# A change to a kernel

A Trainium2 kernel in Tile. Each change is traced through the code before it is run; then its result is given, and at the end why.

## The inputs

From the reference program:

~~~python
D_MODEL = 1024
BATCH = 1
SEQ = 256
DEPTH = 2
N_A_LAYERS = DEPTH // 2
N_B_LAYERS = DEPTH - N_A_LAYERS
A_CHUNK = 128
A_GROUPS = 8
A_WIDTH = 2 * D_MODEL
A_GROUP_DIM = A_WIDTH // A_GROUPS
B_HEADS = 16
B_HEAD_DIM = D_MODEL // B_HEADS
B_BLOCK = 256
B_TOPK = 3
B_QCHUNK = 32
N_EXPERTS = 64
TOP_K = 8
N_GROUPS = 8
TOPK_GROUPS = 4
EXPERT_DIM = 256
SHARED_DIM = 256
ROUTED_SCALE = 2.5
MOE_ROW_BLOCK = 128
RMS_EPS = 1e-6
LN_EPS = 1e-5
NEG_INF = -1e30
kernel_name = 'hybrid_gmlp_moba_moe_yoco'
_drawn_inputs = setup_inputs
def setup_inputs(seed: int = 0) -> dict:
    key = jax.random.key(seed)
    ks = jax.random.split(key, 32)
    f32 = jnp.float32
    def nrm(k, shape, s):
        return jax.random.normal(k, shape, f32) * s
    D = D_MODEL
    return {
        'x': nrm(ks[0], (BATCH, SEQ, D), 1.0),
        'c': nrm(ks[1], (BATCH, D), 1.0),
        'ada_w': nrm(ks[2], (DEPTH, D, 6 * D), 0.2 * D ** -0.5),
        'ada_b': nrm(ks[3], (DEPTH, 6 * D), 0.02),
        'norm_mix': 1.0 + nrm(ks[4], (DEPTH, D), 0.02),
        'norm_ffn': 1.0 + nrm(ks[5], (DEPTH, D), 0.02),
        'a_w_in': nrm(ks[6], (N_A_LAYERS, D, 2 * A_WIDTH), D ** -0.5),
        'a_b_in': nrm(ks[7], (N_A_LAYERS, 2 * A_WIDTH), 0.02),
        'a_ln_g': 1.0 + nrm(ks[8], (N_A_LAYERS, A_WIDTH), 0.02),
        'a_ln_b': nrm(ks[9], (N_A_LAYERS, A_WIDTH), 0.02),
        'a_w_s': nrm(ks[10], (N_A_LAYERS, A_GROUPS, A_CHUNK, A_CHUNK), 0.5 * A_CHUNK ** -0.5),
        'a_b_s': 1.0 + nrm(ks[11], (N_A_LAYERS, A_GROUPS, A_CHUNK), 0.02),
        'a_w_out': nrm(ks[12], (N_A_LAYERS, A_WIDTH, D), A_WIDTH ** -0.5),
        'kv_norm': 1.0 + nrm(ks[13], (D,), 0.02),
        'kv_ada_w': nrm(ks[14], (D, 2 * D), 0.2 * D ** -0.5),
        'kv_ada_b': nrm(ks[15], (2 * D,), 0.02),
        'kv_w_k': nrm(ks[16], (D, D), D ** -0.5),
        'kv_w_v': nrm(ks[17], (D, D), D ** -0.5),
        'b_w_q': nrm(ks[18], (N_B_LAYERS, D, D), D ** -0.5),
        'b_w_o': nrm(ks[19], (N_B_LAYERS, D, D), D ** -0.5),
        'moe_router': nrm(ks[20], (DEPTH, D, N_EXPERTS), D ** -0.5),
        'moe_bias': nrm(ks[21], (DEPTH, N_EXPERTS), 0.01),
        'moe_w_gate': nrm(ks[22], (DEPTH, N_EXPERTS, D, EXPERT_DIM), D ** -0.5),
        'moe_w_up': nrm(ks[23], (DEPTH, N_EXPERTS, D, EXPERT_DIM), D ** -0.5),
        'moe_w_down': nrm(ks[24], (DEPTH, N_EXPERTS, EXPERT_DIM, D), EXPERT_DIM ** -0.5),
        'sh_w_gate': nrm(ks[25], (DEPTH, D, SHARED_DIM), D ** -0.5),
        'sh_w_up': nrm(ks[26], (DEPTH, D, SHARED_DIM), D ** -0.5),
        'sh_w_down': nrm(ks[27], (DEPTH, SHARED_DIM, D), SHARED_DIM ** -0.5),
        'final_norm': 1.0 + nrm(ks[28], (D,), 0.02),
    }
def setup_inputs(seed=0):
    import zlib
    import numpy as np
    out = dict(_drawn_inputs(seed))
    spreads = {}
    factors = {'norm_mix': 8.0,
     'norm_ffn': 3.374,
     'a_b_in': 8.0,
     'a_ln_g': 8.0,
     'a_ln_b': 8.0,
     'a_b_s': 8.0,
     'kv_norm': 8.0,
     'kv_ada_w': 3.145,
     'kv_ada_b': 8.0,
     'final_norm': 2.739}
    for name, (base, spread) in spreads.items():
        noise = np.random.default_rng([zlib.crc32(name.encode()), seed]).standard_normal(out[name].shape)
        drawn = base * np.exp(spread * noise) if base else spread * noise
        out[name] = __import__('jax').numpy.asarray(drawn.astype(out[name].dtype))
    for name, factor in factors.items():
        out[name] = (out[name] * factor).astype(out[name].dtype)
    return out
~~~

## The kernel

This version passes the check below. Parts that the changes do not touch are left out, as marked.

~~~python
from contextlib import ExitStack, nullcontext
import concourse.bass as bass
import concourse.tile as tile
from concourse import mybir
from concourse.bass import ds
from concourse._compat import with_exitstack
F32 = mybir.dt.float32
F32R = mybir.dt.float32r
BF16 = mybir.dt.bfloat16
I32 = mybir.dt.int32
AF = mybir.ActivationFunctionType
ALU = mybir.AluOpType
AX = mybir.AxisListType
P = 128
D = 1024
KT = 8
NE = 64
NJ = 96
RMS_EPS = 1e-6
LN_EPS = 1e-5
STATIC = 2
CAPS = [96] * STATIC + [160, 128, 128, 128] + [96] * 6 + [64] * 17
# ... lines 23 to 34 stand in the diff
BEGIN1 = [(k, ("A", NA + i)) for i, k in enumerate(STEPS1)]
LEAD = 6
# ... lines 37 to 43 stand in the diff
    59, 13, 29, 61, 2, 35, 19, 40, 9, 24, 39, 60, 53, 5, 38, 14, 49, 12, 48, 3, 55, 33, 54, 58, 10, 31, 16,
    22, 57, 42, 4, 47, 18, 37, 17, 62, 34,
]
def _plan():
    units = []
# ... lines 49 to 51 left out
    for k in ORDER:
# ... lines 53 to 57 left out
        while c - base >= 64:
            blocks.append([(k, base, 64)])
            base += 64
        if c - base:
            if pend is None:
                pend = (k, base, 32)
            else:
                blocks.append([pend, (k, base, 32)])
                pend = None
    if pend is not None:
        blocks.append([pend, None])
    for blk in blocks:
# ... lines 70 to 72 left out
        else:
            for s in blk:
                units.append((s[0], s[1]) if s else (NE + 1, 0))
    while len(units) % 8:
        units.append((NE + 1, 0))
# ... lines 78 to 82 left out
def _loads(l):
    last = {}
    for b, blk in enumerate(BLOCKS):
# ... lines 86 to 88 left out
    items = [("e", k) for k in list(range(STATIC)) + [k for k in ORDER if k >= STATIC]]
    for i in reversed(range(NA if l == 0 else 0)):
        items.insert(AMONG[i][0], ("A", i, AMONG[i][1]))
    free = [(-9, 0)] * NOWN + [(-1, 1)] * 2 + [(2 * SHARED_AT - 1, 1)] + [(-2, 1)] * (SLOTS - NOWN - 3)
    own = []
# ... lines 94 to 101 left out
def _tab():
    import numpy as np
    cols = []
    at = 0
    def add(name, a):
        nonlocal at
        a = np.broadcast_to(np.asarray(a, np.float32), (P, np.shape(a)[-1]))
        _TAB[name] = (at, a.shape[1])
        at += a.shape[1]
        cols.append(a)
# ... lines 112 to 122 left out
    key = np.where(e < STATIC, (NE - e) * 32768, NE - 1 - e)
# ... lines 124 to 129 left out
PK = {"c": (0, 8), "bu": (8, 16), "lng": (24, 16), "nmix0": (40, 8), "nffn0": (48, 8),
      "nmix1": (56, 8), "nffn1": (64, 8), "kvn": (72, 8),
      "adab0": (80, 48), "adab1": (128, 48), "kvab": (176, 16)}
NPK = 192
@with_exitstack
def tile_model(ctx: ExitStack, tc: tile.TileContext, A: dict, out: bass.AP):
    nc = tc.nc
    pin = set()
    class Ordered:
        def __init__(self, eng):
            self.eng = eng
# ... lines 141 to 149 left out
    V, S, G, T = (Ordered(e) for e in engines)
    cst = ctx.enter_context(tc.tile_pool(name="cst", bufs=1))
    wp = ctx.enter_context(tc.tile_pool(name="wp", bufs=1))
    big = ctx.enter_context(tc.tile_pool(name="big", bufs=5))
    sb = ctx.enter_context(tc.tile_pool(name="sb", bufs=1))
    ps = ctx.enter_context(tc.tile_pool(name="ps", bufs=4, space=bass.MemoryType.PSUM))
# ... lines 156 to 159 left out
    def b8(shape=(P, KT, 256), dt=F32):
        return big.tile(list(shape), dt, tag="b8", name=nm("b8"))
    def s2(shape, dt=F32):
        return sb.tile(list(shape), dt, tag="s2", name=nm("s2"), bufs=6)
    def h1(shape, dt=F32):
        return sb.tile(list(shape), dt, tag="h1", name=nm("h1"), bufs=5)
    def sm(shape, dt=F32, tag="sm", bufs=5):
        return sb.tile(list(shape), dt, tag=tag, name=nm(tag), bufs=bufs)
    def g4(shape, dt=F32):
        return sb.tile(list(shape), dt, tag="g4", name=nm("g4"), bufs=2)
    def wk(shape=(P, 512), dt=F32):
        return ps.tile(list(shape), dt, tag="wk", name=nm("wk"), bufs=4)
    def ac(shape):
        return ps.tile(list(shape), F32, tag="acc", name=nm("acc"), bufs=4)
    def accs():
        return [ps.tile([P, 512], F32, tag="acc", name=nm("acc"), bufs=4) for _ in range(4)]
    issued = []
    def after(back=1):
        return tc.issue_after(issued[-back]) if len(issued) >= back else nullcontext()
# ... lines 179 to 186 stand in the diff
        return t
    def low(t, src, eng=None):
        (eng or V).tensor_tensor(t[:, 1], src, t[:, 0], ALU.subtract)
    def mm3(out, lhs, rhs, start, stop):
        T.matmul(out, lhs[0], rhs[0], start=start, stop=False, skip_group_check=True)
        T.matmul(out, lhs[0], rhs[1], start=False, stop=False, skip_group_check=True)
        T.matmul(out, lhs[1], rhs[0], start=False, stop=stop, skip_group_check=True)
    pk = cst.tile([P, NPK], F32, name="pk")
    nc.sync.dma_start(pk, A["pk"])
    xt = cst.tile([P, 2, D], F32, name="xt")
    tab = cst.tile([P, NTAB], F32, name="tab")
# ... lines 198 to 200 left out
    def pkc(name):
        a, n = PK[name]
        return pk[:, a:a + n]
    onesf = cst.tile([P, P], F32, name="onesf")
# ... lines 205 to 210 stand in the diff
    V.tensor_copy(identb, ident)
    onesb = cst.tile([P, P], BF16, name="onesb")
    G.memset(onesb, 1.0)
    c64b = cst.tile([P, NE], BF16, name="c64b")
    G.memset(c64b, 64.0)
    tri = cst.tile([P, P], BF16, name="tri")
    G.affine_select(tri, onesb, [[1, P]], ALU.is_ge, 0.0, base=0, channel_multiplier=-1)
    tris = cst.tile([NE, NE], BF16, name="tris")
    G.affine_select(tris, onesb[0:NE, 0:NE], [[1, NE]], ALU.is_gt, 0.0, base=0, channel_multiplier=-1)
    mhalf = cst.tile([P, 2], F32, name="mhalf")
    G.memset(mhalf, -0.5)
    pidxb = cst.tile([NE, 1], BF16, name="pidxb")
    G.iota(pidxb, [[0, 1]], base=0, channel_multiplier=1, allow_small_or_imprecise_dtypes=True)
    cs = cst.tile([P, KT], F32, name="cs")
    S.activation(cs, pkc("c"), AF.Silu)
    def along(cols):
        p = wk((P, P * len(cols)))
        for i, c in enumerate(cols):
# ... lines 229 to 250 stand in the diff
            for j in range(4):
# ... lines 252 to 300 stand in the diff
        return a
    def pieces(x):
        return [x[:, q // 2, 512 * (q % 2):512 * (q % 2) + 512] for q in range(4)]
    def rstd_of(xs, junk):
# ... lines 305 to 312 left out
        V.scalar_tensor_tensor(ms[:, 0:1], mv[:, 0:1], mv[:, 0:1], mv[:, 1:2], ALU.mult, ALU.add)
        V.scalar_tensor_tensor(ms[:, 1:2], ss[:, 0:1], 1.0, ss[:, 1:2], ALU.mult, ALU.add)
        V.tensor_scalar(ms[:, 1:2], ms[:, 1:2], 1.0 / D, None, ALU.mult)
        V.tensor_scalar(ms, ms, RMS_EPS, None, ALU.add)
        r = sm([P, 2], tag="t1", bufs=8)
        G.tensor_tensor(r, ms, mhalf, ALU.pow)
        return r
    def transposed(rt, tags=("wk",) * 4):
        o = []
        for c2 in range(KT // 2):
            pt = ps.tile([P, 2, 256], F32, tag=tags[c2], name=nm(tags[c2]), bufs=4)
            for cc in range(2):
                for tt in range(2):
                    c = 2 * c2 + cc
                    T.transpose(pt[:, cc, tt * P:(tt + 1) * P], rt[:, tt, c * P:(c + 1) * P], ident)
            o.append(pt)
        return o
    class Feat:
        def __init__(self, w, q, src, ep):
            self.w, self.q, self.src, self.ep_ = w, q, src, ep
        def part(self):
            return self.w[:, :, self.q * P:(self.q + 1) * P]
        def mm(self):
            self.p = wk((P, 256))
            for k in range(KT):
                mm3(self.p, [self.h[:, 0, k, :], self.h[:, 1, k, :]], [self.src[0][:, k, :], self.src[1][:, k, :]],
                    k == 0, k == KT - 1)
        def ep(self):
            self.ep_(self.p)
    class Tok:
        def __init__(self, w, kh, src, ep, prev=None):
            self.w, self.kh, self.src, self.ep_, self.prev, self.p = w, kh, src, ep, prev, None
            self.joint = False
        def part(self):
            return self.w[:, 4 * self.kh:4 * self.kh + 4, :]
        def mm(self, ks=range(4)):
            if self.p is None:
                self.p = self.prev.p if self.prev else [ac((P, 256)) for _ in range(2)]
            for tt in range(2):
                for k in ks:
                    kk = 4 * self.kh + k
                    c = slice(tt * P, (tt + 1) * P)
                    mm3(self.p[tt], [self.src[0][:, kk, c], self.src[1][:, kk, c]],
                        [self.h[:, 0, k, :], self.h[:, 1, k, :]], kk == 0 and not (self.joint and tt), kk == KT - 1)
# ... lines 357 to 363 left out
            f.h = high(f.part(), pool)
        if 0 <= k + LA - 1 < len(steps):
            f = steps[k + LA - 1]
            low(f.h, f.part())
# ... lines 368 to 381 stand in the diff
                    active.remove(f)
        for e, t in ((S, ts), (V, tv), (T, tp)):
            credit[e] = min(credit[e], 0) + t
            for f in active:
                while credit[e] > 0 and f.ops[e] and not (e is S and f.left(T)):
# ... lines 387 to 394 stand in the diff
                if not (e is S and f.left(T)):
                    for _, op in f.ops[e]:
# ... lines 397 to 409 stand in the diff
        settled.clear()
# ... lines 411 to 420 stand in the diff
            tmp = [s2((P, 512)) for _ in qs]
            for q, t in zip(qs, tmp):
                V.tensor_tensor(t, acc[q], g[:, 512 * (q % 2):512 * (q % 2) + 512], ALU.mult)
            for q, t in zip(qs, tmp):
                V.tensor_tensor(xs[q], xs[q], t, ALU.add)
    def warm(n):
        junk = wk((P, P))
        for _ in range(n):
            T.matmul(junk, ident, onesf, start=True, stop=True)
    def router(l):
        w = s2((P, KT, NE))
        nc.sync.dma_start(w, A["router"][l].rearrange("p (k e) -> p k e", k=KT))
        eb = sm([P, NE], tag="eb", bufs=1)
        nc.sync.dma_start(eb, A["ebias"][l:l + 1, :].to_broadcast([P, NE]))
        return [w, eb]
    def weigh(l, rw):
        w = rw[0]
        a = scale_of(adaT[l][:, 24:32], pkc(f"nffn{l}"), f"sc2_{l}")
        pc = wk((NE, 1))
        for k in range(KT):
            T.matmul(pc, w[:, k, :], adaT[l][:, 16 + k:17 + k], start=(k == 0), stop=(k == KT - 1))
        col = sm([NE, 1], tag="col", bufs=1)
        S.copy(col, pc)
        dg = sm([NE, NE], tag="dg", bufs=1)
        V.tensor_scalar(dg, ident[0:NE, 0:NE], col, None, ALU.mult)
        yield
        pb = wk((P, NE))
        T.matmul(pb, onesf[0:NE, :], dg, start=True, stop=True)
        cb = sm([P, NE], tag="cb", bufs=1)
        S.copy(cb, pb)
        V.tensor_tensor(w, w, a.unsqueeze(2).to_broadcast([P, KT, NE]), ALU.mult)
        rw += (a, cb)
    def expert(src, own=(None,) * 3):
        return [load(src[:, 2048 * q:2048 * q + 2048], (4, 4, 2)[q], own[q]) for q in range(3)]
    def moe(l, own, rw, first, rest):
        def om(shape, dt=F32, tag="sm", bufs=5):
            return own.tile(list(shape), dt, tag=tag, name=nm(tag), bufs=bufs)
# ... lines 458 to 461 left out
        sh2 = adaT[l][:, 16:24]
        items = list(LOADS[l][0])
        pools = [own if m else None for m in LOADS[l][1]]
        def pool_of(n):
            o = pools[:n]
            del pools[:n]
            return o
        first += [expert(A["wexp"][l * NE + items.pop(0)[1]], pool_of(3)) for _ in range(STATIC)]
# ... lines 470 to 476 left out
        def turn(eng, *cs):
            for c in cs:
                pt = wk((P, 2, 256))
# ... lines 480 to 519 left out
        S.activation(sc, lg, AF.Tanh, scale=0.5)
# ... lines 521 to 573 left out
        V.scalar_tensor_tensor(cm.rearrange("p t (g i) -> p t g i", i=8),
                               gr.unsqueeze(3).to_broadcast([P, 2, 8, 8]), -2.0e38,
# ... lines 576 to 584 left out
        pc = wk((P, 2, NE))
# ... lines 586 to 588 left out
        pn = wk((NE, NE + 2))
# ... lines 590 to 593 left out
        slot = om([P, 2, NE], BF16, tag="slot", bufs=1)
        V.tensor_tensor(slot, pc, sel, ALU.mult)
        keyr = om([NE, NE])
        V.tensor_tensor(keyr, pn[:, 0:NE], tb("key", NE), ALU.add)
# ... lines 598 to 600 left out
        V.tensor_scalar(cnt, pn[:, NE:NE + 1], 1.0 / 64.0, None, ALU.mult)
        rank = om([NE, 1], tag="rank", bufs=1)
        jk = om([NE, NE])
        V.tensor_scalar(jk, keyr, keyc, 0.0, ALU.is_gt, ALU.add, accum_out=rank)
        pr = om([NE, NE], BF16, tag="pr", bufs=1)
        V.tensor_scalar(pr, tb("iota", NE)[:, 0:NE], rank, None, ALU.is_equal)
        po = wk((1, NE))
        T.matmul(po, pidxb, pr, start=True, stop=True)
        order = om([1, NE], I32, tag="order", bufs=1)
        V.tensor_copy(order, po)
        settle()
        close()
        pst = wk((NE, 256))
        for tt in range(2):
# ... lines 615 to 624 stand in the diff
        V.tensor_scalar(puf, tb("rk", NE), rank, None, ALU.is_equal)
        pub = om([NE, NU], BF16, tag="pub", bufs=1)
        V.tensor_copy(pub, puf)
        wsel = om([P, 2, NE])
        wsum = om([P, 2], tag="t1", bufs=8)
        for tt in range(2):
            V.scalar_tensor_tensor(wsel[:, tt, :], cr[:, tt, :], -2.5e38, sc[:, tt, :], ALU.is_lt, ALU.mult,
# ... lines 632 to 634 left out
        for tt in range(2):
            V.tensor_scalar(wsel[:, tt, :], wsel[:, tt, :], wrec[:, tt:tt + 1], 2.5, ALU.mult, ALU.mult)
        ready = all(f.dst is None for f in active)
        if ready:
            gates()
        psu = wk((P, 2, NU))
# ... lines 641 to 643 left out
        close()
        shared_up(4)
        pgt = wk((NE, 256))
        for tt in range(2):
# ... lines 648 to 659 stand in the diff
        gu = om([P, 2, NU, 2], F32R, tag="gu", bufs=1)
        V.tensor_copy(gu[:, :, :, 0], pgu)
        V.tensor_tensor(gu[:, :, :, 1], pgu, gu[:, :, :, 0], ALU.subtract)
        shared_up(12)
        slotU = om([P, 2, NU], tag="slotU", bufs=1)
        V.tensor_tensor(slotU, psu, tb("base").unsqueeze(1).to_broadcast([P, 2, NU]), ALU.subtract)
        weights = dict(enumerate(first[1:]))
        due = []
        def get_w(k):
# ... lines 669 to 675 stand in the diff
                with after(3):
                    e = nc.sync.value_load(order[0:1, kk:kk + 1], min_val=0, max_val=NE - 1)
                weights[kk] = expert(A["wexp"][ds(e + l * NE, 1)].rearrange("o p n -> p (o n)"), pool_of(3))
            return weights[k]
        groups = {}
        def prep(g):
            u0 = 8 * g
            oh = s2((P, 2, 256), F32R)
            V.tensor_tensor(oh.rearrange("p t (u i) -> p t u i", i=32),
                            slotU[:, :, u0:u0 + 8].unsqueeze(3).to_broadcast([P, 2, 8, 32]),
                            tb("iota")[:, 1:33].unsqueeze(1).unsqueeze(1).to_broadcast([P, 2, 8, 32]), ALU.is_equal)
            pu = om([NE, 8, 32], BF16, tag="pu", bufs=2)
            V.tensor_scalar(pu, tb("rk", NE)[:, u0:u0 + 8].unsqueeze(2).to_broadcast([NE, 8, 32]),
                            rank, None, ALU.is_equal)
            groups[g] = [oh, pu, None, b8()]
        def share(g):
            u0 = 8 * g
            oh = groups[g][0]
            pw = wk((P, 2, 8))
# ... lines 695 to 700 left out
            V.tensor_tensor(wm, pw, tb("wmask").unsqueeze(1).to_broadcast([P, 2, 8]), ALU.mult)
# ... lines 702 to 707 left out
        def gather(g, c):
            oh, pu, ws, hg = groups[g]
            pg = wk((P, 2, 256))
            for cc in range(2):
                d = 2 * c + cc
                n = 0
                for tt in range(2):
                    for half in (rh, rl):
                        T.matmul(pg[:, cc, :], half[:, tt, d * P:(d + 1) * P], oh[:, tt, :], start=(n == 0), stop=(n == 3))
                        n += 1
            V.tensor_scalar(hg[:, 2 * c, :], pg[:, 0, :], sc2[:, 2 * c:2 * c + 1], sh2[:, 2 * c:2 * c + 1], ALU.mult, ALU.add)
            S.activation(hg[:, 2 * c + 1, :], pg[:, 1, :], AF.Identity, bias=sh2[:, 2 * c + 1:2 * c + 2],
                         scale=sc2[:, 2 * c + 1:2 * c + 2])
        def gate_up(hsrc, segs):
            pg = wk((P, 256))
            for k in range(KT):
# ... lines 724 to 734 left out
        def flip(hd):
            pt = wk((P, 2, 64))
# ... lines 737 to 789 left out
        def overflow():
# ... lines 791 to 815 left out
            V.tensor_scalar(tj, tj, 64.0, capc, ALU.mult, ALU.add)
            V.tensor_tensor(bmj, tj, ohj, ALU.mult)
# ... lines 818 to 820 left out
            pe = wk((1, NJ))
# ... lines 822 to 824 left out
        def run():
            ht, ys, sts, segs = {}, {}, {}, {}
            i0, _ = _TAB["idx"]
            def finish(b):
                return down(ht.pop(b), segs.pop(b))
            for b in range(nblk + 2):
# ... lines 831 to 836 left out
                if b < nblk:
                    segs[b] = segs_of(b)
                    hg = groups[g][3]
                    pg = gate_up(lambda k, a0, a1: hg[:, k, j * 64 + a0:j * 64 + a1], segs[b])
                    hd = act(pg, groups[g][2][64:128, j // 2, j % 2:j % 2 + 1])
                if 2 <= b < nblk:
                    scatter(sts.pop(b - 2), ys.pop(b - 2))
                if j == 1 and g + 1 < ng:
                    share(g + 1)
                if b == nblk - 1:
                    ht[b] = flip(hd)
                    scatter(sts.pop(b - 1), ys.pop(b - 1))
                if b == nblk or b >= 1 and not late:
                    y = finish(b - 1)
                if b == nblk + 1:
                    warm(10)
                    scatter(sts.pop(b - 2), ys.pop(b - 2))
# ... lines 854 to 859 left out
                if b == nblk or b >= 1 and not late:
                    ys[b - 1] = halves(y)
                if b < nblk:
                    sts[b] = placed(pp, tab[:, i0 + b:i0 + b + 1])
# ... lines 864 to 870 stand in the diff
        run()
        pin.clear()
        ints, ohj, bmj = found
        nov = nc.values_load(ints[0:1, NJ:NJ + 1], min_val=0, max_val=NJ)
        issued.clear()
        with tc.If(nov > 0):
            with tc.For_i(0, nov, 1) as iv:
                e = nc.sync.value_load(ints[0:1, ds(iv, 1)], min_val=0, max_val=NE - 1)
                w = expert(A["wexp"][ds(e + l * NE, 1)].rearrange("o p n -> p (o n)"))
# ... lines 880 to 883 left out
                V.tensor_copy(ob, oc[:, 0:1].to_broadcast([NE, NE]))
                bb = om([NE, P], BF16, tag="bb", bufs=1)
                V.tensor_copy(bb, oc[:, 1:2].to_broadcast([NE, P]))
                pq = wk((P, 8))
                for tt in range(2):
                    T.matmul(pq[:, tt:tt + 1], slotT[:, tt * P:(tt + 1) * P], ob[:, 0:1], start=True, stop=True)
                    T.matmul(pq[:, 2 + tt:3 + tt], GT[:, tt * P:(tt + 1) * P], oc[:, 0:1], start=True, stop=True)
# ... lines 891 to 898 left out
                for tt in range(2):
                    V.tensor_scalar(oh[:, tt], tb("iota")[:, 1:65].unsqueeze(1).to_broadcast([P, 2, 64]), q5[:, tt:tt + 1],
                                    None, ALU.is_equal)
                pw = wk((P, 2))
# ... lines 903 to 906 left out
                hg = s2((P, KT, 64))
                for d in range(KT):
                    pg = wk((P, 64))
                    n = 0
                    for tt in range(2):
                        for half in (rh, rl):
                            T.matmul(pg, half[:, tt, d * P:(d + 1) * P], oh[:, tt, 0, :], start=(n == 0), stop=(n == 3))
                            n += 1
                    V.tensor_scalar(hg[:, d, :], pg, sc2[:, d:d + 1], sh2[:, d:d + 1], ALU.mult, ALU.add)
                sg = [(0, 64, w)]
                pg = gate_up(lambda k, a0, a1: hg[:, k, a0:a1], sg)
                y = halves(down(flip(act(pg, wc[64:128, :])), sg))
# ... lines 919 to 921 left out
        issued.clear()
        return acc
    def phase(name):
        return tc.tile_pool(name=name, bufs=1, reuse_waits="tile")
    with phase("pb") as pool:
        pin.update(engines)
        lnb = wp.tile([2, 2048], F32, tag="w", name=nm("w"), bufs=9)
        nc.sync.dma_start(lnb, A["lnb"][:, 0:2048])
        lns = wp.tile([2, 1024], F32, tag="w", name=nm("w"), bufs=9)
        nc.scalar.dma_start(lns, A["lnb"][:, 2048:3072])
        hT = [pool.tile([P, KT, 256], F32R, tag="hh", name=nm("hh"), bufs=2) for _ in range(2)]
        wT = pool.tile([P, 8, P], F32, tag="wT", name="wT")
        nc.sync.dma_start(wT, A["ws"].rearrange("s (g t) -> s g t", g=8))
        nc.sync.dma_start(xt, A["x"].rearrange("(a p) d -> p a d", p=P))
        wi = [None] * 16
        wo = [None] * 8
        wa = {}
        for q in range(4):
            for i in (q, 4 + q):
                wa[i] = load(A["wada"][0, i])
            if q < PRE:
# ... lines 943 to 948 stand in the diff
                c = 4 * q + i
                g = c // 2
                T.matmul(pt[:, i, :], lnb[:, c * P:(c + 1) * P], lns[:, g * P:(g + 1) * P], start=True, stop=True)
            S.copy(t2[:, 4 * q:4 * q + 4, :], pt)
        for q in range(2):
            pr = wk((1, 512))
            T.matmul(pr, onesf[:, 0:1], wT[:, 4 * q:4 * q + 4, :].rearrange("s g t -> s (g t)"), start=True, stop=True)
            S.copy(lns[0:1, 512 * q:512 * q + 512], pr)
        xn = b8((P, 2, D))
        r = rstd_of(pieces(xt), xn)
# ... lines 959 to 966 stand in the diff
        pr = along([r[:, tt:tt + 1] for tt in range(2)])
        rb = h1((P, 256))
        S.copy(rb, pr)
        for q in range(4):
            V.tensor_tensor(pieces(xn)[q].rearrange("p (c t) -> p c t", c=2), pts[q], rb.unsqueeze(1).to_broadcast([P, 2, 256]),
                            ALU.mult)
        multiply(4)
        bias_rows(2)
        scm = cst.tile([P, KT], F32, name="scm0")
        def modulated(q):
            pt = wk((P, 4))
            for j, i in enumerate((q, 4 + q)):
                fs[i].total(pt[:, 2 * j:2 * j + 2])
            for j, i in enumerate((q, 4 + q)):
                fs[i].close(pt[:, 2 * j:2 * j + 2])
            c = slice(2 * q, 2 * q + 2)
            V.scalar_tensor_tensor(scm[:, c], adaT[0][:, 8 + 2 * q:10 + 2 * q], 1.0, pkc("nmix0")[:, c], ALU.add, ALU.mult)
            for k in (2 * q, 2 * q + 1):
                t = h1((P, 256))
                S.activation(t, pieces(xn)[q][:, 256 * (k % 2):256 * (k % 2) + 256], AF.Identity, bias=adaT[0][:, k:k + 1],
# ... lines 987 to 989 left out
        first = []
        def fetch(x):
            if x[0] == "i":
                wi[x[1]] = load(A["win"][x[1]])
# ... lines 994 to 1002 stand in the diff
        def fetch_bv(a, n):
            bvs[a] = s2((P, n))
            S.dma_start(bvs[a], A["bv"][:, a:a + n].to_broadcast([P, n]))
        for x in QUEUE[:4]:
            fetch(x)
        nc.sync.dma_start(tab, A["tab"])
        rw = router(0)
        weighing = weigh(0, rw)
# ... lines 1011 to 1016 left out
        def v_ep(c, tt, pv):
            dst = v[tt][:, c:c + 256]
            a = c // 512 * 512
            V.tensor_tensor(dst, pv, bvs[a][:, c - a:c - a + 256], ALU.add)
            S.activation(dst, dst, AF.Gelu_apprx_tanh)
# ... lines 1022 to 1024 left out
        def u_ep(c, pu):
            S.activation(uT[c // 8][:, c % 8, :], pu, AF.Gelu_apprx_tanh, bias=pkc("bu")[:, c:c + 1])
        def stats(tt):
# ... lines 1028 to 1032 left out
            G.tensor_tensor(rs2, rs, mhalf[:, 0:1], ALU.pow)
            mvs.append((mv, rs2))
        def layernorm(tt, hf):
            o = v[tt][:, 1024 * hf:1024 * hf + 1024]
            V.tensor_scalar(o, o, mvs[tt][0][:, 0:1], mvs[tt][1], ALU.subtract, ALU.mult)
        class Out:
            def __init__(self, dc):
                self.dc = dc
            def part(self):
                return wo[self.dc // 2][:, self.dc % 2:self.dc % 2 + 1, :]
            def early(self):
                dc = self.dc
                self.pp = wk((P, 2, P))
                for tt in range(2):
                    T.matmul(self.pp[:, tt, :], v[tt][:, dc * P:(dc + 1) * P], wT[:, dc // 2, :], start=True, stop=True)
            def mid(self):
# ... lines 1049 to 1051 left out
                V.scalar_tensor_tensor(sv, self.pp, pkc("lng")[:, dc:dc + 1],
                                       t2[:, dc:dc + 1, :].to_broadcast([P, 2, P]), ALU.mult, ALU.add)
                V.tensor_tensor(u, u, sv.rearrange("p a b -> p (a b)"), ALU.mult)
                self.u = u
                self.y = s2((P, 2, 256), F32R)
                S.copy(self.y[:, 0, :], u)
            def low(self):
                V.tensor_tensor(self.y[:, 1, :], self.u, self.y[:, 0, :], ALU.subtract)
            def mm(self):
                y, h, dc = self.y, self.h, self.dc
                for tt in range(2):
                    for hf in range(2):
                        cs_ = slice(tt * P, (tt + 1) * P)
                        ns_ = slice(hf * 512, (hf + 1) * 512)
                        mm3(acc[2 * tt + hf], [y[:, 0, cs_], y[:, 1, cs_]], [h[:, 0, 0, ns_], h[:, 1, 0, ns_]],
# ... lines 1067 to 1071 left out
        for c in range(16):
            steps.append(Feat(wi[8 + c // 2], c % 2, hT, lambda pu, c=c: u_ep(c, pu)))
# ... lines 1074 to 1082 left out
                steps[2 * i].p = [t[:, 0, :], t[:, 1, :]]
                steps[2 * i].joint = True
            steps[2 * i + q // 2].mm((2 * (q % 2), 2 * (q % 2) + 1))
        modulated(0)
        half(0)
# ... lines 1088 to 1093 stand in the diff
        half(2)
        multiply(2)
        half(1)
        first_mm(1, 0)
# ... lines 1098 to 1118 left out
                steps[2 * i - 1].ep()
        v_stats(0)
        half(k + 1)
        steps[k + 2].h = high(steps[k + 2].part(), pool)
# ... lines 1123 to 1129 stand in the diff
            e = k + 4 - n
            if k == n:
                acc = accs()
            if 0 <= e < 16:
# ... lines 1134 to 1142 left out
                v_stats(128 * (k - 5))
            if k == 18:
                stats(0)
                stats(1)
# ... lines 1147 to 1163 stand in the diff
    first = []
    for x in QUEUE1:
# ... lines 1166 to 1172 stand in the diff
        pin.update(engines)
        sck = scale_of(kvT[:, 8:16], pkc("kvn"), "sck")
        st = sm([P, 4, 6], tag="st", bufs=1)
        for q in (0, 2, 1, 3):
            S.copy(pieces(xt)[q], acc[q])
# ... lines 1178 to 1182 left out
        for tt in range(2):
            V.scalar_tensor_tensor(ms[:, tt:tt + 1], mv[:, tt, 0:1], mv[:, tt, 0:1], mv[:, tt, 1:2], ALU.mult, ALU.add)
        V.tensor_scalar(ms, ms, RMS_EPS, None, ALU.add)
        r = sm([P, 2], tag="t1", bufs=8)
        G.tensor_tensor(r, ms, mhalf, ALU.pow)
        hk = [b8(dt=F32R) for _ in range(2)]
        ks = b8()
        vt = b8((P, 2, D))
        hq = [pool.tile([P, KT, 256], F32R, tag="hh", name=nm("hh"), bufs=2) for _ in range(2)]
        class Pair:
            def __init__(self, hp):
                self.hp = hp
# ... lines 1195 to 1197 left out
            def scores(self):
                hp = self.hp
                self.sx = [(ac if hp < 6 else wk)((P, 384)) for _ in range(2)]
                for tt, o in enumerate((slice(0, 128), slice(128, 384))):
                    for par, sx in enumerate(self.sx):
# ... lines 1203 to 1207 left out
            def maxima(self):
                self.mx = sm([P, 4], tag="t4", bufs=6)
                self.sx = [s[:, o] for o in (slice(0, 128), slice(128, 384)) for s in self.sx]
                for i, s in enumerate(self.sx):
                    V.tensor_reduce(self.mx[:, i:i + 1], s, AX.X, ALU.max, negate=True)
            def exponentials(self):
                self.sums = sm([P, 4], tag="t4", bufs=6)
                self.pm = [h1((P, 2, P)), pool.tile([P, 2, 256], F32, tag="pm", name=nm("pm"), bufs=3)]
                for i, s in enumerate(self.sx):
                    S.activation(self.pm[i // 2][:, i % 2, :], s, AF.Exp, bias=self.mx[:, i:i + 1],
                                 accum_out=self.sums[:, i:i + 1])
            def shares(self):
                self.rc = sm([P, 4], tag="t4", bufs=6)
                V.reciprocal(self.rc, self.sums)
# ... lines 1222 to 1253 left out
        class Back:
            def __init__(self, w, k, hf):
                self.w, self.k, self.hf = w, k, hf
            def part(self):
                return self.w[:, self.k % 4:self.k % 4 + 2, :]
            def mm(self):
                for tt in range(2):
                    for k in range(2):
                        kk = self.k + k
                        c = slice(tt * P, (tt + 1) * P)
                        mm3(acc[2 * tt + self.hf], [oT[0][:, kk, c], oT[1][:, kk, c]],
                            [self.h[:, 0, k, :], self.h[:, 1, k, :]], kk == 0, kk == KT - 1)
# ... lines 1266 to 1268 left out
        for c in range(8):
            steps.append(Feat(wq[c // 2], c % 2, hk, lambda pu, c=c: k_out(c, pu)))
# ... lines 1271 to 1273 left out
        for c in range(8):
            steps.append(Feat(wq[8 + c // 2], c % 2, hq, lambda pu, c=c: pairs[c].queries(pu)))
        for i in range(4):
            for k in (0, 2):
                steps.append(Back(wq[12 + i], 4 * (i // 2) + k, i % 2))
        n = len(steps)
        pts = transposed(xt, ("wk", "wk", "wk", "acc"))
        for k in range(-LA, 0):
            split(steps, k, pool)
        pr = along([r[:, tt:tt + 1] for tt in range(2)])
        warm(10)
        rb = h1((P, 256))
        S.copy(rb, pr)
        rtT = b8()
        xT = [rtT[:, c, :] for c in range(KT)]
        oT = [b8(dt=F32R) for _ in range(2)]
        ts = {}
        for c in range(KT + 2):
            if c < KT:
                V.tensor_tensor(xT[c], pts[c // 2][:, c % 2, :], rb, ALU.mult)
                ts[c] = h1((P, 256))
                S.activation(ts[c], xT[c], AF.Identity, bias=kvT[:, c:c + 1], scale=sck[:, c:c + 1])
            if 1 <= c <= KT:
                V.tensor_copy(hk[0][:, c - 1, :], ts[c - 1])
            if c >= 2:
                (V if c % 4 == 1 else G).tensor_tensor(hk[1][:, c - 2, :], ts[c - 2], hk[0][:, c - 2, :], ALU.subtract)
        rw = router(1)
        weighing = weigh(1, rw)
        mskb = sm([P, P], BF16, tag="mskb", bufs=1)
        G.memset(mskb, 0.0)
        G.affine_select(mskb, mskb, [[-1, P]], ALU.is_ge, -1.0e30, base=0, channel_multiplier=1)
# ... lines 1305 to 1311 stand in the diff
            split(steps, k, pool)
            if k:
                steps[k - 1].ep()
            if 0 <= j - 1 < 8:
# ... lines 1316 to 1328 left out
            if k == 11:
                flush(lambda f: f.at < 16)
                scm = scale_of(adaT[1][:, 8:16], pkc("nmix1"), "scm1")
            for c in range(2 * k - 24, 2 * k - 22) if 12 <= k < 16 else ():
                t = h1((P, 256))
                S.activation(t, xT[c], AF.Identity, bias=adaT[1][:, c:c + 1], scale=scm[:, c:c + 1])
                V.tensor_copy(hq[0][:, c, :], t)
                G.tensor_tensor(hq[1][:, c, :], t, hq[0][:, c, :], ALU.subtract)
            tick(*BUDGET1[k // 4])
            if k == WEIGH1 - 1:
                flush(lambda f: f.dst is None)
            if k >= WEIGH1:
                next(weighing, None)
        flush(lambda f: f.at < 40)
        residual(xt, acc, g1[1])
    with phase("pm1") as own:
        acc = moe(1, own, rw, first, rest)
    fn = b8((P, D))
    nc.sync.dma_start(fn, A["fnorm"].to_broadcast([P, D]))
    yt = b8((P, 2, D))
# ... lines 1349 to 1351 left out
    for q in range(4):
        c = slice(512 * (q % 2), 512 * (q % 2) + 512)
        if q < 2:
            V.tensor_tensor(yo[q], acc[q], fn[:, c], ALU.mult)
            S.activation(yo[q], yo[q], AF.Copy, scale=r[:, 0:1])
        else:
            V.scalar_tensor_tensor(yo[q], acc[q], r[:, 1:2], fn[:, c], ALU.mult, ALU.mult)
# ... lines 1359 to 1400 left out
def kernel(**inputs):
# ... lines 1402 to 1406 left out
    A = {k: nc.dram_tensor(f"in_{k}_dram", v.shape, mybir.dt.from_np(v.dtype), kind="ExternalInput").ap()
# ... lines 1408 to 1413 left out
~~~

## The check

Each version is built for the chip and then run in the instruction-level simulator with its race detector on. The run must end, and the outputs must be finite and agree with the reference within bounds. A version can fail by a data race, a semaphore race, a deadlock, NaN or inf, wrong values, a read of memory that it has not written, or a refusal by the build. The simulator fills memory that was never written with NaN and refuses most reads of bytes that still belong to an earlier tile. Tile gives a tile its slot at its first write; tiles of one tag take their slots in the order in which the code first writes them, while other ready work may be reordered; a deadlock over slots is found when the kernel is built. The race detector takes semaphore waits and drains, with what follows from them, as order. Queue order serves between TensorE's matmuls and transposes, except in the row-tile case below; on another engine it does not order a compute instruction's write after an earlier compute instruction's read, whatever the distance. It also counts as data races, when nothing orders them, two engines on one PSUM bank and 32-partition quadrant, reads included; two matmuls from different row tiles of one tiling mode into one bank and quadrant; and two Pool instructions in which different Q7 cores both read or both write the same 16 partitions, the cores being counted from each operand's start partition. A wait on an engine's compute instruction covers its earlier compute instructions. Most reads of SBUF or PSUM bytes last written under another tensor's name are refused, padding included.

## Change 1, to the kernel above

~~~diff
--- before.py
+++ after.py
@@ -23,12 +23,13 @@
 CAPS += [32] * (NE - len(CAPS))
 LA = 3
 PRE = 3
-ITEMS = [("a", i) for i in (16, 17, 18, 19, *range(8, 16), 20, 21, 22, 23)] + [("k", i) for i in range(8)]
+ITEMS = [("a", i) for i in range(8, 16)] + [("k", i) for i in range(4)]
+ITEMS += [("a", i) for i in range(16, 24)] + [("k", i) for i in range(4, 8)]
 MAIN = [("i", i) for i in range(PRE, 16)] + [("o", i) for i in range(8)]
 QUEUE = MAIN[:1] + [x for p in zip(ITEMS, MAIN[1:]) for x in p]
 QUEUE += [("s", 0)] + ITEMS[len(MAIN) - 1:]
 BEGIN = [(2 * PRE + 2 * i, x) for i, x in enumerate(ITEMS) if 2 * PRE + 2 * i < 46]
-BUDGET = ((1.0, 0.9, 0.9), (1.4, 0.9, 0.9), (0.1, 0.9, 0.9))
+BUDGET = ((1.25, 0.9, 0.9), (1.25, 0.9, 0.9), (1.0, 0.9, 0.9))
 AMONG = [(2, 0)]
 NA = len(AMONG)
 STEPS1 = [0, 0, 0, 2, 4, 6, 8, 10, 14, 16, 16, 17, 18, 19, 20, 21, 22, 23, 25, 26, 27, 28, 29]
@@ -37,7 +38,8 @@
 WEIGH1 = 29
 QUEUE1 = sorted(BEGIN1 + [(2 * i - LEAD, ("q", i)) for i in range(16)], key=lambda x: x[0])
 QUEUE1 = [x for _, x in QUEUE1] + [("s", 0)]
-BUDGET1 = ((1.5, 0.9, 0.9),) * 8
+BUDGET1 = ((1.8, 0.9, 0.9),) * 8
+VECTOR = [("a", 2), ("a", 3), ("k", 0), ("a", 4)] + [("A", i) for i in range(5)]
 SH = -1
 ORDER = [
     0, 63, 21, -1, 52, 56, 1, 32, 7, 46, 43, 36, 45, 6, 25, 23, 44, 15, 20, 26, 27, 30, 51, 8, 11, 50, 28, 41,
@@ -179,8 +181,11 @@
     def load(src, k=KT, own=None):
         w = (own or wp).tile([P, 2048], F32, tag="w", name=nm("w"), bufs=NOWN if own else SLOTS - NOWN)
         with after():
-            issued.append(nc.sync.dma_start(w, src).ins)
+            issued.append(nc.sync.dma_start(w if len(src.shape) == 2 else w.rearrange("p (n c) -> p n c", n=4), src).ins)
         return w.rearrange("p (k n) -> p k n", k=k)
+    def fourth(src, i):
+        a = 4 * (i // 4)
+        return src[a:a + 4].rearrange("n p c -> p n c")[:, :, 512 * (i % 4):512 * (i % 4) + 512]
     def high(src, pool):
         t = pool.tile([P, 2, src.shape[1], src.shape[2]], F32R, tag="scr", name=nm("scr"), bufs=4)
         S.copy(t[:, 0], src)
@@ -205,6 +210,10 @@
     G.memset(onesf, 1.0)
     c32 = cst.tile([P, 1], F32, name="c32")
     G.memset(c32, 1.0 / 32.0)
+    half32 = cst.tile([P, 2], F32, name="half32")
+    G.memset(half32, 0.0)
+    for j in range(4):
+        G.memset(half32[32 * j:32 * j + 32, j % 2:j % 2 + 1], 1.0 / 32.0)
     ident = cst.tile([P, P], F32, name="ident")
     G.affine_select(ident, onesf, [[-1, P]], ALU.is_equal, 0.0, base=0, channel_multiplier=1)
     identb = cst.tile([P, P], BF16, name="identb")
@@ -229,22 +238,11 @@
             T.matmul(p[:, i * P:(i + 1) * P], c.to_broadcast([P, P]), ident, start=True, stop=True)
         return p
     class Sum:
-        def __init__(self, w, biasT, at, dstT, dst=None, mode="v"):
-            self.w, self.biasT, self.at, self.dstT, self.dst, self.mode = w, biasT, at, dstT, dst, mode
-            self.ops = {V: [], S: [], T: []}
-            o = w[:, 0, :]
-            if mode == "p":
-                self.ps = None
-                for q in range(2):
-                    self.add(T, 0.45, lambda q=q: self.four(q))
-                self.add(S, 0.4, lambda: S.copy(o, self.ps))
-                return
-            for k in range(KT):
-                c = cs[:, k:k + 1]
-                if k:
-                    self.add(V, 0.5, lambda k=k, c=c: V.scalar_tensor_tensor(o, w[:, k, :], c, o, ALU.mult, ALU.add))
-                else:
-                    self.add(V, 0.4, lambda c=c: V.tensor_scalar(o, o, c, None, ALU.mult))
+        def __init__(self, w, biasT, at, dstT):
+            self.w, self.biasT, self.at, self.dstT, self.ps = w, biasT, at, dstT, None
+            for q in range(2):
+                self.four(q)
+            S.copy(w[:, 0, :], self.ps)
         def four(self, q):
             if self.ps is None:
                 self.ps = wk((P, 256))
@@ -252,49 +250,91 @@
                 k = 4 * q + j
                 T.matmul(self.ps[32 * j:32 * j + 32, :], cs[:, k:k + 1].to_broadcast([P, 32]), self.w[:, k, :],
                          start=(q == 0), stop=(q == 1))
+        def total(self, pt):
+            for q in range(2):
+                T.matmul(pt[:, q:q + 1], self.w[:, 0, q * P:(q + 1) * P], c32, start=True, stop=True)
+        def close(self, pt):
+            a = self.at
+            V.tensor_tensor(self.dstT[:, a:a + 2], pt, self.biasT[:, a:a + 2], ALU.add)
+    class Group:
+        def __init__(self, vector, biasT, at, dstT, dst):
+            self.vector, self.biasT, self.at, self.dstT, self.dst = vector, biasT, at, dstT, dst
+            self.ops = {V: [], S: [], T: []}
+            self.taken = 0
+            self.o = self.ps = None
+        def take(self, w):
+            t = self.taken
+            self.taken += 1
+            w4 = w.rearrange("p (n k) c -> p n k c", k=2)
+            if self.vector:
+                for kk in range(2):
+                    self.add(V, 1.15 if t or kk else 0.8, lambda kk=kk: self.weigh(w4, t, kk))
+                return
+            self.add(T, 0.9, lambda: self.strips(w4, t))
+            if t == 3:
+                self.o = w[:, 0:2, :]
+                self.add(S, 0.6, lambda: S.copy(self.o, self.ps))
+        def weigh(self, w4, t, kk):
+            o = w4[:, :, 0, :]
+            c = cs[:, 2 * t + kk:2 * t + kk + 1]
+            if t or kk:
+                V.scalar_tensor_tensor(o, w4[:, :, kk, :], c, o if kk else self.o, ALU.mult, ALU.add)
+            else:
+                V.tensor_scalar(o, o, c, None, ALU.mult)
+            self.o = o
+        def strips(self, w4, t):
+            if t == 0:
+                self.ps = wk((P, 2, 256))
+            for kk in range(2):
+                for hf in range(2):
+                    j = 32 * (2 * kk + hf)
+                    T.matmul(self.ps[j:j + 32], cs[:, 2 * t + kk:2 * t + kk + 1].to_broadcast([P, 32]),
+                             w4[:, 2 * hf:2 * hf + 2, kk, :], start=(t == 0), stop=(t == 3))
         def add(self, eng, t, f):
             self.ops[eng].append((t, f))
         def left(self, *engs):
             return sum(t for e in engs for t, _ in self.ops[e])
+        def done(self):
+            return self.taken == 4 and not self.left(V, S, T)
         def begin(self):
             for e in (V, T, S):
                 for _, f in self.ops[e]:
                     f()
                 self.ops[e] = []
         def total(self, pt):
-            for q in range(2):
-                T.matmul(pt[:, q:q + 1], self.w[:, 0, q * P:(q + 1) * P], (c32 if self.mode == "p" else onesf)[:, 0:1],
-                         start=True, stop=True)
+            for j in range(8 if self.vector else 4):
+                w = self.o[:, j // 2, P * (j % 2):P * (j % 2) + P]
+                if self.vector:
+                    T.matmul(pt[:, j:j + 1], w, onesf[:, 0:1], start=True, stop=True)
+                else:
+                    T.matmul(pt.rearrange("p (h j) -> p h j", h=2)[:, :, j], w, half32, start=True, stop=True)
         def close(self, pt):
             a = self.at
-            V.tensor_tensor(self.dstT[:, a:a + 2], pt, self.biasT[:, a:a + 2], ALU.add)
-            if self.dst is not None:
-                narrow.append(self)
+            V.tensor_tensor(self.dstT[:, a:a + 8], pt, self.biasT[:, a:a + 8], ALU.add)
         def finish(self):
-            pt = wk((P, 2))
-            self.total(pt)
-            self.close(pt)
-        def spread(self):
-            S.copy(self.dst, along([self.dstT[:, self.at + q:self.at + q + 1] for q in range(2)]))
-    narrow = []
-    def spread():
-        for f in narrow:
-            f.spread()
-        narrow.clear()
+            if self.dst is None:
+                pt = wk((P, 8))
+                self.total(pt)
+                self.close(pt)
+                return
+            for h in range(2):
+                pg = wk((P, 2, 256))
+                if self.vector:
+                    T.matmul(pg, onesf, self.o[:, 2 * h:2 * h + 2, :], start=True, stop=True)
+                else:
+                    T.matmul(pg, half32[:, h:h + 1].to_broadcast([P, P]), self.o, start=True, stop=True)
+                d = self.dst[:, 512 * h:512 * h + 512]
+                V.tensor_tensor(d, pg.rearrange("p n c -> p (n c)"), d, ALU.add)
     adaT = [cst.tile([P, 48], F32, name=f"adaT{l}") for l in range(2)]
     kvT = cst.tile([P, 16], F32, name="kvT")
     g1 = [None, None]
     g2 = [None, None]
-    def ada(l, i, w, mode="v"):
-        dst = None
-        if i >= 16:
-            n = i - 16
-            if n % 4 == 0:
-                (g1 if n < 4 else g2)[l] = g4((P, D))
-            dst = (g1 if n < 4 else g2)[l][:, 256 * (n % 4):256 * (n % 4) + 256]
-        return Sum(w, pkc(f"adab{l}"), 2 * i, adaT[l], dst, mode)
-    def kvada(i, w, mode="v"):
-        return Sum(w, pkc("kvab"), 2 * i, kvT, mode=mode)
+    def gate(l, i):
+        g = g4((P, D))
+        for h in range(2):
+            b = pkc(f"adab{l}")[:, 8 * i + 4 * h:8 * i + 4 * h + 4]
+            S.copy(g[:, 512 * h:512 * h + 512], along([b[:, q:q + 1] for q in range(4)]))
+        (g1 if i == 4 else g2)[l] = g
     def scale_of(sc, norm, name):
         a = cst.tile([P, KT], F32, name=name)
         V.scalar_tensor_tensor(a, sc, 1.0, norm, ALU.add, ALU.mult)
@@ -368,14 +408,25 @@
     sums = {}
     active = []
     settled = []
-    def begin(x, mode):
-        w = sums.pop(x)
-        active.append(kvada(x[1], w, mode) if x[0] == "k" else ada(int(x[0] == "A"), x[1], w, mode))
+    made = {}
+    def begin(x):
+        key = (x[0], x[1] // 4)
+        if x[1] % 4 == 0:
+            l = int(x[0] == "A")
+            i = key[1]
+            if x[0] == "k":
+                f = Group(key in VECTOR, pkc("kvab"), 8 * i, kvT, None)
+            else:
+                if l and i >= 4:
+                    gate(l, i)
+                f = Group(key in VECTOR, pkc(f"adab{l}"), 8 * i, adaT[l], None if i < 4 else (g1 if i == 4 else g2)[l])
+            active.append(f)
+            made[key] = f
+        made[key].take(sums.pop(x))
     credit = {V: 0, S: 0, T: 0}
     def tick(tv, ts, tp):
-        spread()
         for f in list(active):
-            if not f.left(V, S, T):
+            if f.done():
                 f.age = getattr(f, "age", 0) + 1
                 if f.age > 1:
                     f.finish()
@@ -387,8 +438,6 @@
                     t, op = f.ops[e].pop(0)
                     op()
                     credit[e] -= t
-    def lighter(v=True):
-        return "v" if v and sum(f.left(V) for f in active) < 1 else "p"
     def pump(*engs):
         for e in engs:
             for f in active:
@@ -397,13 +446,11 @@
                         op()
                     f.ops[e] = []
     def settle(n=99):
-        fs = [f for f in active if not f.left(V, S, T)][:n]
-        if fs:
-            pt = wk((P, 2 * len(fs)))
-            for i, f in enumerate(fs):
-                f.total(pt[:, 2 * i:2 * i + 2])
-                settled.append((f, pt[:, 2 * i:2 * i + 2]))
-                active.remove(f)
+        for f in [f for f in active if f.done() and f.dst is None][:n]:
+            pt = wk((P, 8))
+            f.total(pt)
+            settled.append((f, pt))
+            active.remove(f)
     def close():
         for f, pt in settled:
             f.close(pt)
@@ -411,10 +458,10 @@
     def flush(which=lambda f: True):
         for f in list(active):
             if which(f):
+                assert f.taken == 4
                 f.begin()
                 f.finish()
                 active.remove(f)
-        spread()
     def residual(x, acc, g):
         xs = pieces(x)
         for qs in ((0, 2), (1, 3)):
@@ -615,10 +662,9 @@
             T.matmul(pst[:, tt * P:(tt + 1) * P], slot[:, tt, :], identb, start=True, stop=True)
         pump(S)
         while sums:
-            rest("p")
+            rest(1)
             pump(T, S)
         shared_up(16 - SH1)
-        spread()
         slotT = om([NE, 256], BF16, tag="slotT", bufs=1)
         V.tensor_copy(slotT, pst)
         puf = om([NE, NU], tag="puf", bufs=1)
@@ -648,12 +694,11 @@
             T.transpose(pgt[:, tt * P:(tt + 1) * P], wsel[:, tt, :], ident)
         settle()
         close()
-        spread()
+        GT = om([NE, 256], tag="GT", bufs=1)
+        S.copy(GT, pgt)
         if not ready:
             flush(lambda f: f.dst is not None)
             gates()
-        GT = om([NE, 256], tag="GT", bufs=1)
-        S.copy(GT, pgt)
         pgu = wk((P, 2, NU))
         for tt in range(2):
             T.matmul(pgu[:, tt, :], GT[:, tt * P:(tt + 1) * P], puf, start=True, stop=True)
@@ -669,7 +714,7 @@
             while k not in weights:
                 x = items.pop(0)
                 if x[0] == "A":
-                    sums[x[:2]] = load(A["wada"][1, x[1]], own=pool_of(1)[0])
+                    sums[x[:2]] = load(fourth(A["wada"][1], x[1]), own=pool_of(1)[0])
                     due.append((x[2], x[:2]))
                     continue
                 kk = x[1]
@@ -864,7 +909,7 @@
                     if j == 3 and g + 2 < ng:
                         prep(g + 2)
                 while due and due[0][0] <= b:
-                    begin(due.pop(0)[1], lighter())
+                    begin(due.pop(0)[1])
                 tick(1.6, 0.9, 0.9)
                 next(over, None)
         over = overflow()
@@ -943,6 +988,7 @@
                 wi[q] = load(A["win"][q])
         G.affine_select(wT, wT, [[0, 8], [1, P]], ALU.is_ge, 0.0, base=0, channel_multiplier=-1)
         t2 = b8((P, 16, P))
+        gate(0, 4)
         def bias_rows(q):
             pt = wk((P, 4, P))
             for i in range(4):
@@ -959,8 +1005,7 @@
         pts = transposed(xt, ("acc",) * 4)
         fs = {}
         def multiply(i):
-            fs[i] = ada(0, i, wa[i], "p")
-            fs[i].begin()
+            fs[i] = Sum(wa[i], pkc("adab0"), 2 * i, adaT[0])
         bias_rows(0)
         multiply(0)
         bias_rows(1)
@@ -994,9 +1039,9 @@
             elif x[0] == "o":
                 wo[x[1]] = load(A["wout"][x[1]], 2)
             elif x[0] == "a":
-                sums[x] = load(A["wada"][0, x[1]])
+                sums[x] = load(fourth(A["wada"][0], x[1]))
             elif x[0] == "k":
-                sums[x] = load(A["wkva"][x[1]])
+                sums[x] = load(fourth(A["wkva"], x[1]))
             elif x[0] == "s":
                 first.append(expert(A["wsh"][0]))
         bvs = {}
@@ -1088,6 +1133,7 @@
         bias_rows(3)
         multiply(1)
         first_mm(0, 0)
+        gate(0, 5)
         multiply(5)
         modulated(1)
         first_mm(0, 1)
@@ -1123,7 +1169,7 @@
         for k in range(k, n + 16):
             for at, x in BEGIN:
                 if at == k:
-                    begin(x, lighter(k < 30))
+                    begin(x)
             if k in (6, 10):
                 fetch_bv(512 * (k + 2) // 4, 512)
             split(steps, k, pool)
@@ -1147,17 +1193,16 @@
             if 20 <= k < 24:
                 layernorm(k % 2, (k - 20) // 2)
             if k == 41:
-                flush(lambda f: f.dstT is adaT[0])
+                flush(lambda f: f.dstT is adaT[0] and f.dst is None)
             if k >= 42:
                 next(weighing, None)
-            tick(*((0, 0.9, 0.9) if 17 <= k < 20 or k > 45 else BUDGET[k // 16]))
+            tick(*((0, 0.9, 0.9) if k > 45 else BUDGET[k // 16]))
         settle()
         close()
-        spread()
         residual(xt, acc, g1[0])
-    def rest(*modes):
-        for x, m in zip(list(sums), modes):
-            begin(x, m)
+    def rest(n):
+        for x in list(sums)[:n]:
+            begin(x)
     with phase("pm0") as own:
         acc = moe(0, own, rw, first, rest)
     wq = {}
@@ -1166,7 +1211,7 @@
         if x[0] == "q":
             wq[x[1]] = load(A["wqkvo"][x[1]], KT if x[1] < 12 else 4)
         elif x[0] == "A":
-            sums[x] = load(A["wada"][1, x[1]])
+            sums[x] = load(fourth(A["wada"][1], x[1]))
         elif x[0] == "s":
             first.append(expert(A["wsh"][1]))
     with phase("pe") as pool:
@@ -1305,7 +1350,7 @@
         for k in range(n):
             for at, x in BEGIN1:
                 if at == k:
-                    begin(x, lighter())
+                    begin(x)
             j = k - 17
             if 0 <= j - 1 < 8:
                 pairs[j - 1].maxima()
~~~

### Trace

1. The hunks, in order.
 - Constants: `ITEMS` is reordered, `BUDGET`/`BUDGET1` change, `VECTOR` is new.
 - `load` takes a 3-D source; `fourth` slices four weight blocks by 512 columns.
 - `half32`, [128,2] F32 in `cst`: five Pool memsets between `c32` and `ident`.
 - `Sum` keeps only the PSUM form; the new `Group` gathers four loads, in tag `w` and, for strips, one held `wk` bank.
 - `gate` seeds a `g4` tile with the bias.
 - `begin`, `tick`, `settle`, `flush`: bookkeeping by group; `spread` and `lighter` go.
 - `moe`: `rest(1)`, `GT` moved ahead of `gates()`.
 - Phases: `gate(0, 4)`, `gate(0, 5)`, fetches through `fourth`.

2. Loads. `src[a:a + 4]` of [4,128,2048] becomes p n c, cut to 512 columns at 512*(i%4), so the DMA moves [128,4,512] into `w.rearrange("p (n c) -> p n c", n=4)`: 4*512 = 2048. With k = 8, `w` is then [128,8,256], and `w4` has n = 4, k = 2. Block n, piece t, inner kk holds original row block 2t+kk. `cs[:, 2 * t + kk:...]` names the same one. For i = 16, 18, 19: t = 0, 2, 3, as `BEGIN` follows `ITEMS` order. The arithmetic agrees. Expert sources stay 2-D and take the old branch.

3. Queue counts. `MAIN` has 13+8 = 21 entries and `ITEMS` 8+4+8+4 = 24. The zip uses 20 items, and `ITEMS[len(MAIN) - 1:]` appends the other four. `BEGIN` takes 6+2i < 46, so i = 0..19: a8 at 6, a16 at 30, a23 at 44. k4..k7 are left for `rest(1)`, where `while sums` runs four times. No item is lost.

4. Vector groups. t=0, kk=0: `o` is scaled in place. kk=1: `o = w4[kk=1]*c + o`, the old `o` being kk=0. t=1, kk=0 adds `self.o` from the former tile. Each output coincides exactly with an input, element for element. After t=3, `self.o` is [128,4,256], and `total` runs j = 0..7 over 128-column blocks into `pt[:, j:j+1]`. Eight columns match `close`'s `a:a + 8`.

5. Strips. For (kk,hf) = (0,0),(0,1),(1,0),(1,1) the output starts at 0, 32, 64, 96, each [32,2,256] = one 2 KiB bank. Could one start clear another's bits? The Trainium skill's PSUM page says the zero region is the bank times the quadrants written, and each strip is its own quadrant. Every lhsT spans all 128 rows, so there are no separate row tiles. t=0 starts, t=1,2 accumulate, t=3 stops.

6. `half32` values: column 0 is 1/32 on strips 0 and 2 (hf=0), column 1 on strips 1 and 3. The strided output `[:, :, j]` puts hf in columns j and 4+j. `finish` broadcasts column h as stationary and writes [128,512]. Each strip holds 32 equal rows, so 1/32 restores the value. Correct.

7. Does a reader meet an unfinished group? `flush` at k==41 is for a2, a3, complete at k=20. At k==11 in `pe`, `f.at < 16` means A0 and A1, whose last item A7 begins at `STEPS1[6]` = 8. k==28 needs A15, `STEPS1[14]` = 20. a4 has 8 vector operations, cost 8.85, fed at 30..36. At 1.0 a step from 32 it runs out well before 46, and `finish` follows after two ticks. The asserts hold.

8. `g4` has two slots. `gate(0, 4)` and `gate(0, 5)` fill both. `gate(1, 4)` comes in `pe` when A16 begins, after `residual(xt, acc, g1[0])` has used the first. `gate(1, 5)` follows the use of g2[0] in `moe(0)`. No cycle. Each `d` is written by `S.copy` before `V.tensor_tensor` reads it.

9. A held `wk` bank: only a5, k1 and A5 use strips. A5's t=0 begins at k=26. Pair 7 has its maxima at j-1 = 7, k = 25; the placement of its scores and exponentials is left out. Three other banks remain. Whether that is enough in the omitted `Out` lines cannot be read off; nothing printed forms a cycle.

10. A0 is begun in `moe(0)`, and its `self.o` is next read in `pe`, where A1 is taken. Could its tile be in the closing `own` pool? The decision is in omitted `_loads` lines, after six pieces for the two static experts. Not decidable; left open.

11. Pool memsets. `G.memset(half32, 0.0)` starts at partition 0, so cores 2,3 write 32..63 and cores 6,7 write 96..127. `G.memset(half32[32 * j:...])` with j=1 starts at 32. The check counts cores from the operand's start partition, so cores 0,1 write 32..63; j=2: cores 0,1 on 64..95; j=3: cores 0,1 on 96..127. Against the zero memset the bytes overlap, and the tracked write-after-write can give a wait. Among j=0..3 the partitions are disjoint.

12. Is the next instruction ordered as well? `G.affine_select(ident, onesf, ...)` writes `ident` from partition 0: cores 2..7 write 32..127, the partitions just written by cores 0,1. The only input it shares is `onesf`, whose memset precedes all five. A wait for `onesf` covers earlier Pool instructions, not the later memsets at j=1,2,3. The bytes of `ident` and `half32` differ, so no tracked dependency joins them. Does Pool queue order close it? The Trainium skill's GPSIMD page says consecutive Pool instructions are no barrier between the cores. The check's rule names two Pool instructions whose different cores both write the same 16 partitions, without asking for shared bytes; counting reads against reads shows that byte overlap is not the criterion. An order edge without a semaphore does not count.

13. Could a later wait separate them? `identb` is on Vector and waits for `ident`, after the conflict. `G.memset(onesb, 1.0)` and `c64b` also start at 0 and also share no bytes with `half32`. No printed line puts a Pool wait between j=3 and `ident`. An automatic wait for this case would be builder behaviour not stated.

14. Weighing. The arithmetic, shapes, group completion and gate slots agree. Steps 9 and 10 stay open through omitted lines. The fault met first is at the start: offset Pool memsets followed by a full-partition Pool write with no wait. The forecast is a data race, with doubt over whether the builder inserts a wait of its own.

Verdict before the run: it fails with a data race (chance of passing: 43 in 100).

### Result

The version passed the check. It also gave the right result on a Trainium2 chip.

## Why change 1 passed

A near version deadlocked:

~~~text
DeadlockException: Deadlock detected!
Tile wk_1619_9135 (needed by I-9136, InstMatmult from kernel.py::146) is waiting for a slot of tag 'wk' of pool 'ps' (bufs=4); all of that tag's slots are held by wk_1588_9026, wk_1616_9124, wk_1617_9127, wk_1618_9132.
Tile w_1681_9416 (needed by I-9417, InstDMACopy from kernel.py::184) is waiting for a slot of tag 'w' of pool 'wp' (bufs=9); all of that tag's slots are held by w_1324_7385, w_1325_7387, w_1326_7389, w_1327_7391, w_1558_8906, w_1654_9299, w_1655_9301, w_1656_9303, w_1680_9414.
If the tiles on a line above must be live at the same time, raise bufs= for their tag or give some of them another tag.
[cut]
~~~

From that version to this one:

~~~diff
--- before.py
+++ after.py
@@ -695,9 +695,9 @@
         settle()
         close()
+        GT = om([NE, 256], tag="GT", bufs=1)
+        S.copy(GT, pgt)
         if not ready:
             flush(lambda f: f.dst is not None)
             gates()
-        GT = om([NE, 256], tag="GT", bufs=1)
-        S.copy(GT, pgt)
         pgu = wk((P, 2, NU))
         for tt in range(2):
~~~

The place that the diff points to is `moe`'s use of the four `wk` slots. `psu` stays live until `slotU` reads it, and `pgt` stays live until `S.copy(GT, pgt)`. If a gate group is still active, `flush(lambda f: f.dst is not None)` calls `finish`, which writes two more `wk` tiles, and `gates()` follows. A5 can get that far: its `at` is 40, so `flush(lambda f: f.at < 40)` in `pe` skips it.

This version copies `pgt` to `GT` before that block, so the slot comes back before the flush asks for more. In the near version the copy stood after `gates()`. Its message shows `wk_1619_9135`, wanted by a matmul, while wk_1588, 1616, 1617 and 1618 hold all four slots. The message does not name variables, but only `pgt`'s reader moved between the two versions, so `pgt` is one of them. The other holders are not identified, and the bodies of `shared_up` and `gates` are not printed. Its reader then stood behind the work that wanted the slot, and the stalled `w` load is likely a consequence.

The rule behind the message is that a slot is not free until the holder's last reader has run.

The race detector reported nothing at the Pool memsets. The four strips overlap `half32`'s zero fill in bytes, which Tile tracks. `ident` has other bytes, but the check counts two cores that write the same 16 partitions without asking for shared bytes, so an order that counts must have separated them. The printed lines do not show which.

The trace in hindsight. The forecast of steps 13 and 14 was wrong. Step 12 read the check's rule rightly: shared bytes are not required, and different cores do write the same 16 partitions of `half32` and `ident`. Step 13 then went from no printed wait to no wait, and step 14 made that the verdict, although both left room for a wait of the builder's own. What separated the two is not shown.

Step 9 asked the right question about held `wk` banks but looked only at `pe` and the omitted `Out` lines. It never went to `moe`, where the moved `S.copy(GT, pgt)` sits before a flush that opens more `wk` tiles. Step 1 listed that move and no later step tested it. Listing `psu`, `pgt` and the two `pg` tiles of `finish`, with A5's `at` of 40 escaping the last flush, would have shown where the move matters. Those four alone would fit in four slots, so the count could not have proved the deadlock without the omitted lines. The race named as the fault is not in the passing version.

To carry over. When a change makes deferred work open more PSUM tiles of a shared tag, count the tiles live at each place that flushes it, and check that enough of their readers come before the flush to leave it a slot. For Pool instructions with different start partitions, look for a wait or an explicit drain that separates them, and leave the verdict open where the printed lines do not show it.
